# A change to a kernel

A Trainium2 kernel in raw Bass. Each change is traced through the code before it is run; then its result is given, and at the end why.

## The inputs

From the reference program:

~~~python
D_MODEL = 1024
BATCH = 1
SEQ = 256
DEPTH = 1
N_MIXERS = 2
RMS_EPS = 1e-6
GN_EPS = 1e-6
NEG_INF = -1e30
NSA_HEADS = 16
NSA_HEAD_DIM = 64
NSA_KV_GROUPS = 4
NSA_Q_PER_GROUP = NSA_HEADS // NSA_KV_GROUPS
NSA_WIDTH = NSA_HEADS * NSA_HEAD_DIM
NSA_KV_WIDTH = NSA_KV_GROUPS * NSA_HEAD_DIM
CMP_BLOCK = 32
CMP_STRIDE = 16
CMP_HIDDEN = 256
SLC_BLOCK = 64
SLC_TOPN = 16
SLC_Q_BLOCK = 32
WIN_SIZE = 512
WIN_Q_BLOCK = 128
FORCED_SCORE = 1e3
NSA_PROJ = NSA_WIDTH + 6 * NSA_KV_WIDTH + 3 * NSA_HEADS + 3 * NSA_WIDTH
REL_BUCKETS = 32
REL_MAX_DIST = 128
RET_HEADS = 4
RET_QK_DIM = 256
RET_V_DIM = 512
RET_QK_WIDTH = RET_HEADS * RET_QK_DIM
RET_WIDTH = RET_HEADS * RET_V_DIM
RET_CHUNK = 128
ROPE_BASE = 10000.0
RET_PROJ = 2 * RET_QK_WIDTH + 2 * RET_WIDTH
DEPTH_2 = 2
D_MIX = D_MODEL
SB_WIDTH = D_MIX // 2
CONV_WIDTH = D_MIX - SB_WIDTH
SB_HEAD_DIM = 64
SB_HEADS = SB_WIDTH // SB_HEAD_DIM
CONV_K = 3
Q_BLOCK = 128
D_FF = 7 * D_MODEL // 2
N_EXPERTS = 8
TOP_K = 2
def setup_inputs(seed=0):
    out = dict(first_inputs(seed))
    for name, value in second_inputs(seed + 1).items():
        if name != "x":
            out[name + "_2"] = value
    return out
def setup_inputs(seed=0):
    import zlib
    import numpy as np
    out = dict(_drawn_inputs(seed))
    spreads = {}
    factors = {'q_norm_g_2': 5.585,
     'k_norm_g_2': 4.736,
     'conv_b_2': 3.216,
     'attn_out_g_2': 2.892,
     'ple_norm_g_2': 81.075,
     'conv_out_g_2': 3.533,
     'ffn_norm_g_2': 4.069}
    for name, (base, spread) in spreads.items():
        noise = np.random.default_rng([zlib.crc32(name.encode()), seed]).standard_normal(out[name].shape)
        drawn = base * np.exp(spread * noise) if base else spread * noise
        out[name] = __import__('jax').numpy.asarray(drawn.astype(out[name].dtype))
    for name, factor in factors.items():
        out[name] = (out[name] * factor).astype(out[name].dtype)
    return out
~~~

## The kernel

This version passes the check below. Parts that the changes do not touch are left out, as marked.

~~~python
from contextlib import ExitStack
import numpy as np
import concourse.bass as bass
from concourse import mybir
F32 = mybir.dt.float32
F32R = mybir.dt.float32r
I32 = mybir.dt.int32
U32 = mybir.dt.uint32
ALU = mybir.AluOpType
ACT = mybir.ActivationFunctionType
AX = mybir.AxisListType.X
P = 128
S = 256
NT = S // P
D = 1024
KD = D // P
NB = 512
KU = 4
# ... lines 19 to 29 left out
FF = 3584
NFB = FF // NB
# ... lines 32 to 34 left out
SPL = 3
AHEAD = SPL - 1
UNITS_ROUND = 2 * NFB * 2 + FF // (KU * P) * 2
# ... lines 38 to 77 left out
    before = nsa + mix(0) + ffn("dense_w1_2", "dense_w3_2", "dense_w2_2") + ple(0) + mix(1)
    return before, ffn("moe_w1_2", "moe_w3_2", "moe_w2_2"), ple(1)
def first_unit_of():
    at, out = 0, {}
# ... lines 82 to 88 left out
def build(nc, t, out):
    U = first_unit_of()
    B = {}
# ... lines 92 to 95 left out
        B[name] = nblk
# ... lines 97 to 100 left out
    for name, n, units in (("kv_c", 1, 2), ("q", 2, 2), ("kv_s", 1, 2), ("kv_w", 1, 2), ("gate", 1, 1),
                           ("cmp", 2, 2), ("z", 6, 2), ("nsa_out", 2, 2), ("in0", 6, 2), ("o0", 4, 1),
                           ("ffn0", BLOCKS_ROUND, 2), ("in1", 6, 2), ("o1", 4, 1), ("ffn1", BLOCKS_ROUND, 2)):
# ... lines 104 to 109 left out
    before, per_round, after = weight_units()
    assert len(before) == U["ffn1"] and len(per_round) == UNITS_ROUND
    with ExitStack() as ctx:
        def sb(name, shape, dt=F32, scope=ctx):
            return scope.enter_context(nc.sbuf_tensor(name, shape, dt))
        def fill(name, used, scope=ctx):
            used = -(-used // 32) * 32
            if used % LINE:
                sb(name, [P, (LINE - used % LINE) // 4], scope=scope)
        fill("front", FRONT)
        raw = sb("raw", [P, RAW, KU * NB])
        whi = sb("whi", [P, SPL, KU * NB], F32R)
# ... lines 122 to 129 stand in the diff
            a, n = SMALL[name]
            return con[:, a:a + n]
        ident, ntri, nones, negm, stri, ones, place_ = (part("square")[:, i * P:(i + 1) * P] for i in range(7))
        keep = stri
        tril8, bdiag = part("tril"), part("diag")
        gains = part("gains").rearrange("p (i k) -> p i k", k=KD)
        ogain = part("ogain").rearrange("p (i k) -> p i k", k=KD)
        qkg = part("qkg").rearrange("p (i j) -> p i j", j=2)
        convw = part("convw").rearrange("p (i k j) -> p i k j", i=2, j=4)
        rw = part("rw").rearrange("p (k e) -> p k e", e=NE)
# ... lines 140 to 203 left out
        with ExitStack() as ff:
            gt = sb("gt", [P, NT, NB], scope=ff)
            ht = sb("ht", [P, NT, NB], scope=ff)
# ... lines 207 to 244 left out
        ps = ctx.enter_context(nc.psum_tensor("ps", [P, 8, NB], F32))
# ... lines 246 to 249 left out
        def sem(name, each_round=0):
            per[name] = each_round
            return ctx.enter_context(nc.semaphore(name))
        unit_loaded = [sem(f"unit_loaded{s}", 16 * UNITS_ROUND // RAW) for s in range(RAW)]
        high_done, low_done, half_used = (sem(n, 2 * UNITS_ROUND) for n in ("high_done", "low_done", "half_used"))
        banks_free = [sem(f"banks_free{i}", BLOCKS_ROUND // 2) for i in range(2)]
        hidden_turned, hidden_high, hidden_low = (
# ... lines 257 to 262 stand in the diff
        rows_cleared = sem("rows_cleared")
        rows_ready = sem("rows_ready")
        dispatched = sem("dispatched")
        rows_stored = [sem(f"rows_stored{half}", 16) for half in range(2)]
        xin_loaded = sem("xin_loaded", 16)
# ... lines 268 to 310 left out
        h_ready = sem("h_ready")
        first_gain_loaded = sem("first_gain_loaded")
        factor_diag_done = sem("factor_diag_done")
        factor_spread = sem("factor_spread")
        factor_copied = sem("factor_copied")
# ... lines 316 to 378 left out
        class Prog:
            def __init__(self):
                self.r, self.n, self.split, self.post = None, 0, 0, False
            def at(self, semaphore, n):
                k = per[semaphore.name]
                return n if self.r is None or not k else self.r * k + n
            def through(self, b):
                end = block_end[b] if not (self.post and b >= B["ple1"]) else U["ple1"] + last_ple_end[b - B["ple1"]]
                return self.at(half_used, 2 * end)
            def freed(self, b):
                count = len([x for x in range(b % 2, b + 1, 2) if x not in z_blocks])
                return self.at(banks_free[b % 2], count)
# ... lines 391 to 401 stand in the diff
        def turned(k, half, q):
            return 4 * (k - 1) + 2 * half + q + 1
        def normed(k, half, q):
            return 4 * (k - (k > 5)) + 2 * half + q + 1
        def tiles(half, q):
# ... lines 407 to 409 left out
        def mix_tile(j):
            return (j + KU) % KD
        def factor(T):
            return st[:, 8 + T:9 + T]
        def unit_columns(v, post):
            if (v >= U["ffn1"]) != post:
                return KU * NB if v >= U["o1"] else before[v][2] * before[v][4]
            _, _, nk, _, n = after[v - U["ffn1"]] if post else before[v]
            return nk * n
# ... lines 419 to 422 left out
        def _(sp):
            g = Prog()
            sp.dma_start(part("first"), t["small"][:, 0:FIRST]).then_inc(first_gain_loaded, 16)
# ... lines 426 to 428 left out
            def load(u, unit, e=None):
                n = unit[2] * unit[4]
                s = u % RAW
                if u >= RAW:
                    sp.wait_ge(low_done, g.at(low_done, 2 * (u - RAW + 1)))
# ... lines 434 to 440 left out
            def store(half, n, semaphore):
                sp.wait_ge(y_copied, g.at(y_copied, half + 1))
                sp.dma_start(y_dram[half][bass.ds(n, 1)].rearrange("a p n -> p (a n)"),
                             yo[:, half * NB:(half + 1) * NB]).then_inc(semaphore, 16)
            def round_loads(r, e):
                g.r = r
                for j, unit in enumerate(per_round):
# ... lines 448 to 451 left out
                    if j == 2 * NFB:
                        sp.wait_ge(dispatched, 64)
                        sp.wait_ge(gathered, g.at(gathered, 2))
                        sp.dma_start(xin[:], tokens_dram[bass.ds(r + 1, 1)].rearrange("a p d -> p (a d)"))\
                            .then_inc(xin_loaded, 16)
                for half in range(2):
                    sp.wait_ge(rows_stored[half], g.at(rows_stored[half], 16))
# ... lines 459 to 483 left out
        def _(pool):
            def small(semaphore, dst, src):
                pool.dma_start(dst, src).then_inc(semaphore, 16)
# ... lines 487 to 521 left out
            def fetch(k, T, half, dst, semaphore):
# ... lines 523 to 539 left out
            pool.tensor_tensor(h[:], h[:], y_low[:], ALU.add).then_inc(low_added, 1)
# ... lines 541 to 545 left out
        def _(act):
            g = Prog()
            def step(ins):
                g.n += 1
                ins.then_inc(act_step, 1)
                act.wait_ge(act_step, g.n)
            AC = nc.scalar.activation
            def split_to(u, then=None):
                while g.split <= u:
                    v = g.split
                    n = unit_columns(v, g.post)
                    act.wait_ge(unit_loaded[v % RAW], g.at(unit_loaded[v % RAW], 16 * (v // RAW + 1)))
                    for half in range(2):
                        if v >= SPL:
                            last = half if unit_columns(v - SPL, g.post) == n else 1
                            act.wait_ge(half_used, g.at(half_used, 2 * (v - SPL) + last + 1))
# ... lines 562 to 564 left out
                        AC(whi[:, v % SPL, c], raw[:, v % RAW, c], ACT.Copy).then_inc(high_done, 1)
# ... lines 566 to 579 left out
            def start_router(u):
# ... lines 581 to 584 left out
                AC(p_high_1[:], pt_in[:], ACT.Copy).then_inc(ph_done, 1)
                split_to(u + 1)
                for half in range(2):
                    b = B["o1"] + 2 + half
                    c = slice(half * NB, (half + 1) * NB)
                    for T in range(NT):
                        if half and T == 0:
                            act.wait_ge(h_row, 1)
                        else:
                            act.wait_ge(banks_free[b % 2], g.freed(b))
# ... lines 595 to 620 left out
            def flat(x):
                return x.rearrange("p a n -> p (a n)")
            def evac(b, dst, src=None, func=ACT.Copy):
                act.wait_ge(half_used, g.through(b))
                AC(dst, both(b) if src is None else src, func).then_inc(banks_free[b % 2], 1)
            def evac_scaled(b, k, dst, n=NB, func=ACT.Copy):
                act.wait_ge(half_used, g.through(b))
# ... lines 628 to 644 left out
            AC(revb[:], ps[0:NH, 4, 0:LREV], ACT.Copy).then_inc(rev_ready, 1)
            split_to(U["q"] + 1)
            b = B["kv_c"]
            act.wait_ge(half_used, g.through(b))
# ... lines 649 to 658 left out
            AC(xwh[:], xw[:], ACT.Copy).then_inc(window_high, 1)
            for i in range(2):
                split_to(U["kv_s"] + 2 * i + 3)
                b = B["kv_s"] + i
                act.wait_ge(half_used, g.through(b))
# ... lines 664 to 669 left out
                if i == 0:
                    act.wait_ge(q_turned, 1)
                    AC(flat(qT[:]), flat(ps[:, 4:8, :]), ACT.Copy).then_inc(qT_done, 1)
# ... lines 673 to 676 left out
            AC(kT[:].rearrange("p a g n -> p (a g n)"), flat(ps[:, 4:8, :]), ACT.Copy).then_inc(kT_done, 1)
# ... lines 678 to 685 left out
            def z_silu(n):
                b = B["z"] + n
                act.wait_ge(half_used, g.through(b))
# ... lines 689 to 696 left out
            def att(i):
# ... lines 698 to 700 left out
                nk = (T + 1) * P
                act.wait_ge(logits_done, i + 1)
                for r in range(RG):
                    ins = AC(sg[:, i % 2, r, 0:nk], sg[:, i % 2, r, 0:nk], ACT.Exp, scale=SC,
                             bias=ast_[:, i, 1, r:r + 1], accum_out=ast_[:, i, 2, r:r + 1])
                ins.then_inc(exp_done, 1)
            for kind, i in NSA_ORDER:
                if kind == "a":
                    att(i)
                elif kind == "s":
                    z_silu(i)
                elif kind == "z" and i % 2 == 0:
# ... lines 713 to 719 stand in the diff
                b = B["nsa_out"] + i
                c = slice(i * NB, (i + 1) * NB)
                split_to(U["in0"] + i)
                if i:
                    AC(st[:, 22:23], epst[:, 0:1], ACT.Sqrt)
                if i:
                    act.wait_ge(post_squares, 2)
                act.wait_ge(half_used, g.through(b))
                for T in range(NT):
                    o = (18 if i else 4) + T
                    if T:
                        act.wait_ge(post_product, i + 1)
                    ins = AC(zt[:, T, :], ps[:, pair(b) + T, :], ACT.Square, accum_out=st[:, o:o + 1])
                    ins.then_inc(post_squares, 1)
            act.wait_ge(post_squares, 4)
            act.wait_ge(post_summed, 1)
# ... lines 736 to 752 stand in the diff
            def expert(last_extra):
                ub, bb, fb = U["ffn1"], B["ffn1"], NFB
                def turn(f):
                    act.wait_ge(hidden_turned, g.at(hidden_turned, f + 1))
                    AC(mTh[:, f * KU:(f + 1) * KU, :], ps[:, 6 + f % 2, :].rearrange("p (k n) -> p k n", k=KU),
                       ACT.Copy).then_inc(hidden_high, 1)
                for f in range(NFB):
                    b = bb + 2 * f
                    split_to(ub + 4 * f + 1 + AHEAD)
                    act.wait_ge(half_used, g.through(b))
                    act.wait_ge(banks_free[(b - 1) % 2], g.freed(b - 1))
                    AC(gt[:, 0, :], ps[:, pair(b), :], ACT.Silu).then_inc(banks_free[b % 2], 1)
# ... lines 765 to 767 left out
                split_to(ub + 4 * NFB + 1 + AHEAD)
                turn(NFB - 1)
                split_to(ub + 4 * NFB + 5 + AHEAD)
                last_extra()
                def copy_result(half):
                    act.wait_ge(rows_stored[half], g.at(rows_stored[half], 16))
                    act.wait_ge(half_used, g.at(half_used, 2 * (U["ffn1"] + UNITS_ROUND - 1 + half)))
                    AC(yo[:, half * NB:(half + 1) * NB], ps[:, 4 + half, :], ACT.Copy).then_inc(y_copied, 1)
                split_to(ub + UNITS_ROUND - 1 + AHEAD, lambda: copy_result(0))
                copy_result(1)
            def mix(i):
# ... lines 779 to 785 left out
                for j in range(2):
                    split_to(iu + 2 * j + 1 + AHEAD)
                    evac_scaled(ib + j, 3 * i + 1, qk[:, j])
                    if j == 0:
                        act.wait_ge(factor_spread, 2 * i + 1)
                        AC(factor_cols, ps[:, 4, 0:S], ACT.Copy).then_inc(factor_copied, 1)
# ... lines 792 to 800 left out
                def log_part(hb):
# ... lines 802 to 807 left out
                    AC(spa[:], spa[:], ACT.Ln, bias=ones[:, 0:1]).then_inc(ln_done, 1)
# ... lines 809 to 821 left out
                act.wait_ge(banks_free[(ib + 5) % 2], g.freed(ib + 5))
# ... lines 823 to 847 left out
            def ple():
                ub, bb = U["ple0"], B["ple0"]
                start(3, ub)
                act.wait_ge(p_loaded, 16)
                AC(ptTh[:], pt_in[:], ACT.Copy).then_inc(ph_done, 1)
# ... lines 853 to 857 left out
            def last_ple():
                ub, bb = U["ple1"], B["ple1"]
# ... lines 860 to 870 left out
                for T in range(NT):
                    act.wait_ge(gate_row, T + 1)
                    AC(pg[:, 1, T], ps[:, pair(b) + T, :], ACT.Sigmoid, scale=factor(T)).then_inc(gate_row_made, 1)
# ... lines 874 to 884 left out
            def split_gathered(n):
                for half in range(2):
                    act.wait_ge(gathered, g.at(gathered, 2 * n + half + 1))
# ... lines 888 to 902 left out
        def _(dve):
            g = Prog()
            def step(ins):
                g.n += 1
                ins.then_inc(dve_step, 1)
                dve.wait_ge(dve_step, g.n)
            V = nc.vector
            def split_to(u):
                while g.split <= u:
                    v = g.split
                    n = unit_columns(v, g.post)
                    for half in range(2):
                        dve.wait_ge(high_done, g.at(high_done, 2 * v + half + 1))
                        c = slice(half * n // 2, (half + 1) * n // 2)
                        V.tensor_tensor(wlo[:, v % SPL, c], raw[:, v % RAW, c], whi[:, v % SPL, c].bitcast(F32),
                                        ALU.subtract).then_inc(low_done, 1)
# ... lines 919 to 1024 left out
            def att(i):
                if i < 16:
                    T, half = (i // 2) % 2, (i // 4) % 2
                    grp = 2 * half + i % 2
                    nk = (T + 1) * P
# ... lines 1030 to 1032 left out
                    for r in range(RG):
                        hh = grp * RG + r
                        bank = 4 + 2 * (i % 2) + r % 2
# ... lines 1036 to 1066 left out
            def z_product(n):
# ... lines 1068 to 1073 left out
                else:
                    step(V.tensor_tensor(ob[:, :, c], zt[:], ob[:, :, c], ALU.mult))
                    V.tensor_tensor(y[:, :, c], y[:, :, c], ob[:, :, c], ALU.add).then_inc(z_used, 1)
# ... lines 1077 to 1080 left out
            for kind, i in NSA_ORDER:
                if kind == "a":
                    att(i)
                elif kind == "y":
                    z_product(i)
                elif kind == "z" and i % 2 == 0:
# ... lines 1087 to 1095 stand in the diff
            for i in range(2):
                b = B["nsa_out"] + i
                c = slice(i * NB, (i + 1) * NB)
                split_to(U["in0"] + i)
                dve.wait_ge(half_used, g.through(b))
                for T in (1, 0):
                    if T == 0:
                        dve.wait_ge(post_squares, 2 * i + 1)
                    V.tensor_tensor(ob[:, T, c], ps[:, pair(b) + T, :], postg[:, c], ALU.mult)\
                        .then_inc(post_product if T else banks_free[b % 2], 1)
                if i == 0:
                    dve.wait_ge(post_squares, 2)
                    V.tensor_scalar(st[:, 4:6], st[:, 4:6], 1.0 / D, EPS, ALU.mult, ALU.add).then_inc(post_summed, 1)
            dve.wait_ge(post_product, 2)
            for b in (B["nsa_out"], B["nsa_out"] + 1):
                dve.wait_ge(banks_free[b % 2], g.freed(b))
            dve.wait_ge(post_root, 1)
            step(V.reciprocal(st[:, 10:12], st[:, 6:8]))
            for half in range(2):
                for q in range(2):
                    c = slice((half * KU + 2 * q) * P, (half * KU + 2 * q + 2) * P)
                    for T in range(NT):
                        ins = V.scalar_tensor_tensor(out=h[:, T, c], in0=ob[:, T, c], scalar=st[:, 10 + T:11 + T],
                                                     in1=h[:, T, c], op0=ALU.mult, op1=ALU.add)
                    ins.then_inc(h_ready, 1)
            def dense():
                ub, bb = U["ffn0"], B["ffn0"]
# ... lines 1123 to 1130 stand in the diff
                                    hTh[:, f * KU:(f + 1) * KU, :].bitcast(F32), ALU.subtract).then_inc(hidden_low, 1)
                for f in range(NFB):
                    split_to(ub + 4 * f + 1 + AHEAD)
                    b = bb + 2 * f
# ... lines 1135 to 1141 stand in the diff
                    b += 1
                    dve.wait_ge(gate_made, f + 1)
# ... lines 1144 to 1151 stand in the diff
                split_to(ub + UNITS_ROUND - 1)
                for j in range(2):
# ... lines 1154 to 1160 stand in the diff
                        turned_low(3, 0)
            def expert(extra):
                ub, bb = U["ffn1"], B["ffn1"]
                def turn(f):
                    dve.wait_ge(hidden_high, g.at(hidden_high, NFB + f + 1))
                    k = slice(f * KU, (f + 1) * KU)
                    V.tensor_tensor(mTl[:, k, :], ps[:, 6 + f % 2, :].rearrange("p (k n) -> p k n", k=KU),
                                    mTh[:, k, :].bitcast(F32), ALU.subtract).then_inc(hidden_low, 1)
                for f in range(NFB):
                    b = bb + 2 * f + 1
                    split_to(ub + 4 * f + 3 + AHEAD)
                    dve.wait_ge(half_used, g.through(b))
                    dve.wait_ge(banks_free[(b - 1) % 2], g.freed(b - 1))
                    V.tensor_tensor(ht[:, 0, :], gt[:, 0, :], ps[:, pair(b), :], ALU.mult)\
                        .then_inc(banks_free[b % 2], 1)
                    if f < NFB - 1:
                        split_to(ub + 4 * (f + 1) + 1 + AHEAD)
                        turn(f)
                split_to(ub + 4 * NFB + 1 + AHEAD)
                turn(NFB - 1)
                split_to(ub + 4 * NFB + 5 + AHEAD)
                extra()
                split_to(ub + UNITS_ROUND - 1 + AHEAD)
            def spread_factor(k, diagonal):
# ... lines 1185 to 1187 left out
                ins.then_inc(factor_diag_done, 1)
            def mix(i):
# ... lines 1190 to 1201 left out
                for j in range(2):
                    split_to(iu + 2 * j + 1 + AHEAD)
                    dve.wait_ge(banks_free[(ib + j) % 2], g.freed(ib + j))
# ... lines 1205 to 1219 left out
                dve.wait_ge(factor_copied, 2 * i + 1)
                step(V.tensor_tensor(factor_squares, factor_cols, factor_cols, ALU.mult))
                dve.wait_ge(banks_free[(ib + 3) % 2], g.freed(ib + 3))
# ... lines 1223 to 1239 left out
                dve.wait_ge(banks_free[(ib + 3) % 2], g.freed(ib + 3))
                dve.wait_ge(half_used, g.through(b))
# ... lines 1242 to 1244 left out
                dve.wait_ge(banks_free[b % 2], g.freed(b))
# ... lines 1246 to 1258 left out
                dve.wait_ge(half_used, g.through(b))
# ... lines 1260 to 1272 left out
                def add_part(b):
                    j = (b - B[f"o{i}"]) % 2
                    dve.wait_ge(half_used, g.through(b))
                    for T in range(NT):
                        c = slice(j * NB, (j + 1) * NB)
                        ins = V.scalar_tensor_tensor(out=h[:, T, c], in0=ps[:, pair(b) + T, :],
                                                     scalar=st[:, 28 + T:29 + T], in1=h[:, T, c], op0=ALU.mult,
                                                     op1=ALU.add)
                        if T == 0 and b == B["o1"] + 3:
                            ins.then_inc(h_row, 1)
                    ins.then_inc(banks_free[b % 2], 1)
# ... lines 1284 to 1286 left out
                V.tensor_copy(st[:, 24:26], ps[:, pair(B[f"o{i}"] + 1), 0:NT]).then_inc(conv_sums_copied, 1)
# ... lines 1288 to 1301 left out
                dve.wait_ge(banks_free[(B[f"o{i}"]) % 2], g.freed(B[f"o{i}"]))
                dve.wait_ge(banks_free[(B[f"o{i}"] + 1) % 2], g.freed(B[f"o{i}"] + 1))
# ... lines 1304 to 1321 left out
            def ple():
                ub, bb = U["ple0"], B["ple0"]
# ... lines 1324 to 1330 left out
                for j in range(2):
                    b = bb + 2 * j + 1
                    dve.wait_ge(banks_free[(b - 1) % 2], g.freed(b - 1))
                    dve.wait_ge(half_used, g.through(b))
# ... lines 1335 to 1338 left out
                    dve.wait_ge(banks_free[b % 2], g.freed(b))
                    c = slice(j * NB, (j + 1) * NB)
                    V.tensor_tensor(h[:, :, c], h[:, :, c], pm[:, 0], ALU.add).then_inc(h_half, 1)
# ... lines 1342 to 1352 left out
            def last_ple():
                ub, bb = U["ple1"], B["ple1"]
# ... lines 1355 to 1365 left out
                dve.wait_ge(banks_free[b % 2], g.freed(b))
                step(V.tensor_tensor(pm[:, 0], pm[:, 0], pg[:, 0], ALU.mult))
                V.tensor_tensor(h[:, :, 0:NB], h[:, :, 0:NB], pm[:, 0], ALU.add).then_inc(h_half, 1)
                for T in range(NT):
                    dve.wait_ge(gate_row_made, T + 1)
                    step(V.tensor_tensor(pm[:, 1, T], pm[:, 1, T], pg[:, 1, T], ALU.mult))
                    V.tensor_tensor(h[:, T, NB:D], h[:, T, NB:D], pm[:, 1, T], ALU.add).then_inc(h_last, 1)
# ... lines 1373 to 1460 left out
        def _(pe):
# ... lines 1462 to 1465 left out
            def split_view(u, nk, n):
                s = u % SPL
                return (whi[:, s, 0:nk * n].rearrange("p (k n) -> p k n", k=nk),
                        wlo[:, s, 0:nk * n].rearrange("p (k n) -> p k n", k=nk))
            def products(u, nk, n, hi, lo, k0, outs, first, last, middle=None, halves=(0, 1), norm=None):
                wh, wl = split_view(u, nk, n)
                for half in halves:
                    if half and middle:
                        middle()
                    ks = range(half * nk // 2, (half + 1) * nk // 2)
# ... lines 1476 to 1504 left out
            def block(u, b, hi, lo, kt=KD, n=NB, nt=NT, units=None, norm=None, between=None):
                bank = pair(b)
# ... lines 1507 to 1515 left out
            def start_block(b):
                back = b - 2 if b - 2 not in z_blocks else B["z"] - (2 if (b - B["z"]) % 2 == 0 else 1)
                if back >= 0:
                    pe.wait_ge(banks_free[back % 2], g.freed(back))
# ... lines 1520 to 1525 left out
            def turn_rows(k, half):
                if k in (2, 5):
# ... lines 1528 to 1530 left out
                    else:
                        pe.wait_ge(banks_free[b % 2], g.freed(b))
                elif k == 3:
                    pe.wait_ge(h_ready, 4 + half + 1)
# ... lines 1535 to 1543 left out
                for j, T in pairs:
                    if (k, half, j, T) == (5, 1, KU, 1):
                        pe.wait_ge(banks_free[b % 2], g.freed(b))
                    if k == 1 and j % 2 == 0 and T == 0:
                        pe.wait_ge(h_ready, j // 2 + 1)
# ... lines 1549 to 1563 left out
            pe.wait_ge(banks_free[(B["kv_c"]) % 2], g.freed(B["kv_c"]))
# ... lines 1565 to 1574 left out
            pe.wait_ge(banks_free[(B["q"]) % 2], g.freed(B["q"]))
            pe.wait_ge(banks_free[(B["q"] + 1) % 2], g.freed(B["q"] + 1))
# ... lines 1577 to 1580 left out
            pe.wait_ge(banks_free[(B["kv_s"]) % 2], g.freed(B["kv_s"]))
            pe.wait_ge(banks_free[(B["kv_w"]) % 2], g.freed(B["kv_w"]))
# ... lines 1583 to 1594 left out
            pe.wait_ge(banks_free[(B["cmp"]) % 2], g.freed(B["cmp"]))
            pe.wait_ge(banks_free[(B["cmp"] + 1) % 2], g.freed(B["cmp"] + 1))
# ... lines 1597 to 1645 left out
            def att(i):
# ... lines 1647 to 1660 left out
                if i < 16:
                    T, half, br = (i // 2) % 2, (i // 4) % 2, i // 8
                    grp = 2 * half + i % 2
                    nk = (T + 1) * P
# ... lines 1665 to 1706 left out
            def unit_T(u, b, v, norm=None):
                if v == 0:
                    start_block(b)
                wh, wl = split_view(u, KU, NB)
                for half in range(2):
                    if norm is not None and v == 0 and half:
                        turn_rows(norm, 1)
                    ks = range(half * KU // 2, (half + 1) * KU // 2)
                    pe.wait_ge(high_done, g.at(high_done, 2 * u + half + 1))
                    if norm is not None:
                        pe.wait_ge(xh_done, normed(norm, v, half))
                        for k in ks:
                            kk = v * KU + k
# ... lines 1720 to 1723 left out
                        pe.wait_ge(low_done, g.at(low_done, 2 * u + half + 1))
                        for k in ks:
                            kk = v * KU + k
                            for c in range(4):
                                o = ps[:, pair(b) + c // 2, (c % 2) * S:(c % 2 + 1) * S]
                                mm(o, wl[:, k, c * P:(c + 1) * P], xh[:, kk, :], start=False, stop=False,
                                   skip_group_check=True)
                        pe.wait_ge(xl_done, normed(norm, v, half))
                        for k in ks:
                            kk = v * KU + k
                            for c in range(4):
                                o = ps[:, pair(b) + c // 2, (c % 2) * S:(c % 2 + 1) * S]
                                ins = mm(o, wh[:, k, c * P:(c + 1) * P], xl[:, kk, :], start=False,
                                         stop=kk == KD - 1, skip_group_check=True)
                        ins.then_inc(half_used, 1)
                        continue
                    for k in ks:
                        kk = v * KU + k
                        for c in range(4):
                            o = ps[:, pair(b) + c // 2, (c % 2) * S:(c % 2 + 1) * S]
                            w_ = wh[:, k, c * P:(c + 1) * P]
                            mm(o, w_, xh[:, kk, :], start=kk == 0 and c % 2 == 0, stop=False, skip_group_check=True)
                            mm(o, w_, xl[:, kk, :], start=False, stop=False, skip_group_check=True)
                    pe.wait_ge(low_done, g.at(low_done, 2 * u + half + 1))
                    for k in ks:
                        kk = v * KU + k
                        for c in range(4):
                            o = ps[:, pair(b) + c // 2, (c % 2) * S:(c % 2 + 1) * S]
# ... lines 1752 to 1773 stand in the diff
                ub, bb = U["ffn1"], B["ffn1"]
                def turn_hidden(f):
                    pe.wait_ge(banks_free[(bb + 2 * f + 1) % 2], g.freed(bb + 2 * f + 1))
                    if f >= 2:
                        pe.wait_ge(hidden_low, g.at(hidden_low, NFB + f - 1))
                    for k in range(KU):
                        ins = turn(ps[:, 6 + f % 2, k * P:(k + 1) * P], ht[:, 0, k * P:(k + 1) * P])
                    ins.then_inc(hidden_turned, 1)
                def second_half():
                    pe.wait_ge(gather_low, g.at(gather_low, 2))
                for f in range(NFB):
                    block(ub + 4 * f, bb + 2 * f, *x, nt=1, between=second_half if f == 0 else None)
                    if f:
                        turn_hidden(f - 1)
                    block(ub + 4 * f + 2, bb + 2 * f + 1, *x, nt=1)
                u, nk = ub + 4 * NFB, FF // P
                for k0 in range(0, nk, KU):
                    if k0 == 0:
                        pe.wait_ge(hidden_low, g.at(hidden_low, 2 * NFB - 1))
                        pe.wait_ge(y_copied, g.at(y_copied, 2))
                    if k0 == KU:
                        turn_hidden(NFB - 1)
                    if k0 == 3 * KU:
                        extra()
                    if k0 == nk - KU:
                        pe.wait_ge(hidden_low, g.at(hidden_low, 2 * NFB))
# ... lines 1800 to 1802 left out
            def mix(i):
# ... lines 1804 to 1808 left out
                for j in range(3):
                    block(iu + 2 * j, ib + j, *X, norm=3 * i + 1 if j == 0 else None)
                    if j == 0:
                        pe.wait_ge(factor_diag_done, 2 * i + 1)
                        mm(ps[:, 4, 0:S], ones, factor_diag, start=True, stop=True).then_inc(factor_spread, 1)
                pe.wait_ge(qk_normed, 2 * i + 2)
                pe.wait_ge(factor_copied, 2 * i + 1)
# ... lines 1816 to 1832 left out
                def stick(hb):
                    pe.wait_ge(sp_done, 2 * i + hb + 1)
                    for a in range(4):
                        for o, w_, x in (((0, S), ntri, (0, S)), ((S, S + P), ntri, (S, S + P)),
                                         ((P, S), nones, (S, S + P)), ):
                            mm(ps[:, 4 + a, o[0]:o[1]], w_, spb[:, a, x[0]:x[1]], start=False, stop=False,
                               skip_group_check=True)
                        for c in (0, S):
                            ins = mm(ps[:, 4 + a, c:c + P], ident, negm, start=False, stop=c == S,
                                     skip_group_check=True)
# ... lines 1843 to 1870 left out
                unit_T(iu + 8, ib + 4, 0)
                unit_T(iu + 9, ib + 4, 1)
                unit_T(iu + 10, ib + 5, 0)
                stick(0)
                unit_T(iu + 11, ib + 5, 1)
# ... lines 1876 to 1878 left out
                sums(pair(B[f"o{i}"] + 1), KU)
# ... lines 1880 to 1887 left out
                project(2, (0,))
                pe.wait_ge(mix_squares, 2 * i + 2)
                pe.wait_ge(mixl_done, 2 * i + 2)
                sums(7, 0)
                project(2, (1,))
# ... lines 1893 to 1899 stand in the diff
                turn_rows(4, 0)
                block(ub + 5, bb + 3, tile_of(ptTh), tile_of(ptTl), kt=2)
            def keep_busy(n, u):
                for _ in range(n):
                    mm(ps[:, 5, :], order[:, 1, :], whi[:, u % SPL, 0:NB], start=True, stop=True)
            def last_ple():
                ub, bb = U["ple1"], B["ple1"]
                pe.wait_ge(pl_done, 2)
                for j in range(2):
                    block(ub + j, bb + j, tile_of(p_high_1), tile_of(p_low_1), kt=2)
                pe.wait_ge(high_done, g.at(high_done, 2 * (ub + 2) + 2))
                pe.wait_ge(y_copied, g.at(y_copied, 2))
                keep_busy(6, ub + 2)
                turn_rows(6, 0)
                block(ub + 2, bb + 2, *X, norm=6)
                b = bb + 3
                start_block(b)
                for T in range(NT):
                    o, rows = ps[:, pair(b) + T, :], slice(T * P, (T + 1) * P)
                    for u in (ub + 4, ub + 5):
                        wh, wl = split_view(u, KU, NB)
                        pe.wait_ge(high_done, g.at(high_done, 2 * u + 2))
                        for k in range(KU):
                            kk = (u - ub - 4) * KU + k
                            mm(o, xh[:, kk, rows], wh[:, k, :], start=kk == 0, stop=False)
                            mm(o, xl[:, kk, rows], wh[:, k, :], start=False, stop=False)
                        pe.wait_ge(low_done, g.at(low_done, 2 * u + 2))
                        for k in range(KU):
                            kk = (u - ub - 4) * KU + k
# ... lines 1929 to 1935 left out
            pe.wait_ge(high_done, 2 * U["ffn1"] + 2)
# ... lines 1937 to 1948 left out
            pe.wait_ge(banks_free[(B["o1"] + 2) % 2], g.freed(B["o1"] + 2))
            pe.wait_ge(banks_free[(B["o1"] + 3) % 2], g.freed(B["o1"] + 3))
# ... lines 1951 to 1957 left out
            def turn_tokens():
                pe.wait_ge(xin_loaded, g.at(xin_loaded, 16))
                pe.wait_ge(hidden_low, g.at(hidden_low, 2 * NFB))
# ... lines 1961 to 1976 left out
            with pe.Fori(0, rounds) as r:
                g.r = r
                pe.wait_ge(gather_low, g.at(gather_low, 1))
# ... lines 1980 to 2012 left out
def packed_weights(given):
    def unit(u):
        name, k0, nk, c0, n = u
# ... lines 2016 to 2018 left out
    before, per_round, after = weight_units()
# ... lines 2020 to 2024 left out
    for j, (name, k0, nk, c0, n) in enumerate(per_round):
# ... lines 2026 to 2089 left out
~~~

## The check

Each version is built for the chip and then run in the instruction-level simulator with its race detector on. The run must end, and the outputs must be finite and agree with the reference within bounds. A version can fail by a data race, a semaphore race, a deadlock, NaN or inf, wrong values, a read of memory that it has not written, or a refusal by the build. The simulator fills memory that was never written with NaN and refuses most reads of bytes that still belong to an earlier tile.

## Change 1, to the kernel above

~~~diff
--- before.py
+++ after.py
@@ -122,8 +122,8 @@
         wlo = sb("wlo", [P, SPL, KU * NB], F32R)
         h = sb("h", [P, NT, D])
         tok = sb("tok", [P, NT, D])
-        xh = sb("xh", [P, KD, S], F32R)
-        xl = sb("xl", [P, KD, S], F32R)
+        xx = sb("xx", [P, KD, 2, S], F32R)
+        xh, xl = xx[:, :, 0, :], xx[:, :, 1, :]
         con = sb("con", [P, SMALL_WORDS])
         fill("con_end", 4 * SMALL_WORDS)
         def part(name):
@@ -257,6 +257,9 @@
             sem(n, NFB) for n in ("hidden_turned", "hidden_high", "hidden_low"))
         act_step, dve_step = sem("act_step"), sem("dve_step")
         gate_made = sem("gate_made")
+        gate_scaled = sem("gate_scaled")
+        gate_part = sem("gate_part")
+        hidden_part = sem("hidden_part")
         hidden_made = sem("hidden_made")
         pick_done = sem("pick_done")
         zeros_set = sem("zeros_set")
@@ -391,11 +394,13 @@
         def pair(b):
             return 2 * (b % 2)
         dense_diag, dense_cols = tok[:, 0, 0:S], tok[:, 0, S:2 * S]
+        def wide(b):
+            return 4 * ((b - B["ffn0"]) % 2)
+        def dense_out(T, half):
+            return ps[:, 2 * half + T, :]
+        spread_place = ps[:, pair(B["ffn0"] + 1), 0:S]
         def turned_place(k, j):
-            if k == 3:
-                bank = 4 + j // KU + 2 * (j % KU // 2)
-            else:
-                bank = 4 + j // 2
+            bank = 4 + j // 2
             return ps[:, bank, (j % 2) * S:(j % 2 + 1) * S]
         def pv_place(j):
             return ps[:, 4 + 2 * j:6 + 2 * j, 3 * P:4 * P]
@@ -713,7 +718,8 @@
                     split_to(U["z"] + i // 2 + AHEAD)
             for half in range(2):
                 act.wait_ge(y_turned, half + 1)
-                AC(flat(xh[:, half * KU:(half + 1) * KU]), flat(ps[:, 4 + 2 * half:6 + 2 * half, :]), ACT.Copy)\
+                AC(xh[:, half * KU:(half + 1) * KU, :],
+                   ps[:, 4 + 2 * half:6 + 2 * half, :].rearrange("p b (k n) -> p (b k) n", n=S), ACT.Copy)\
                     .then_inc(yh_done, 1)
             split_to(U["nsa_out"] + 3)
             for i in range(2):
@@ -736,17 +742,25 @@
             for T in range(NT):
                 ins = AC(st[:, 6 + T:7 + T], st[:, 18 + T:19 + T], ACT.Sqrt, scale=1.0 / D, bias=st[:, 4 + T:5 + T])
             ins.then_inc(post_root, 1)
+            def copy_part(b, dst, free, n):
+                act.wait_ge(half_used, g.through(b))
+                if n:
+                    act.wait_ge(free, n)
+                return AC(dst[:].rearrange("p t n -> p (t n)").rearrange("p (k n) -> p k n", n=S),
+                          ps[:, wide(b):wide(b) + 4, S:2 * S], ACT.Copy)
             def dense():
                 ub, bb = U["ffn0"], B["ffn0"]
                 for f in range(NFB):
                     split_to(ub + 4 * f + 1 + AHEAD)
                     if f == 0:
                         act.wait_ge(factor_spread, 2)
-                        AC(dense_cols, ps[:, 4, 0:S], ACT.Copy).then_inc(factor_copied, 1)
-                    b = bb + 2 * f
-                    act.wait_ge(banks_free[b % 2], g.freed(b))
+                        AC(dense_cols, spread_place, ACT.Copy).then_inc(factor_copied, 1)
+                    if f:
+                        copy_part(b, gt, hidden_made, f).then_inc(gate_part, 1)
+                    act.wait_ge(gate_scaled, f + 1)
                     AC(gt[:], gt[:], ACT.Silu).then_inc(gate_made, 1)
                     split_to(ub + 4 * f + 3 + AHEAD)
+                    copy_part(b + 1, ht, hidden_low, f).then_inc(hidden_part, 1)
                     act.wait_ge(hidden_made, f + 1)
                     AC(flat(hTh[:, f * KU:(f + 1) * KU, :]), flat(ht[:]), ACT.Copy).then_inc(hidden_high, 1)
                 split_to(ub + UNITS_ROUND - 1)
@@ -1087,9 +1101,9 @@
                     split_to(U["z"] + i // 2 + AHEAD)
             for half in range(2):
                 dve.wait_ge(yh_done, half + 1)
-                V.tensor_tensor(xl[:, half * KU:(half + 1) * KU].rearrange("p k n -> p (k n)"),
-                                ps[:, 4 + 2 * half:6 + 2 * half, :].rearrange("p b n -> p (b n)"),
-                                xh[:, half * KU:(half + 1) * KU].rearrange("p k n -> p (k n)").bitcast(F32),
+                V.tensor_tensor(xl[:, half * KU:(half + 1) * KU, :],
+                                ps[:, 4 + 2 * half:6 + 2 * half, :].rearrange("p b (k n) -> p (b k) n", n=S),
+                                xh[:, half * KU:(half + 1) * KU, :].bitcast(F32),
                                 ALU.subtract).then_inc(yl_done, 1)
             split_to(U["nsa_out"] + 3)
             dve.wait_ge(postg_loaded, 16)
@@ -1123,8 +1137,9 @@
                 cols = dense_cols.unsqueeze(1).broadcast_to([P, 4, S])
                 gate_, hidden = (x[:].rearrange("p t n -> p (t n)").rearrange("p (k n) -> p k n", n=S)
                                  for x in (gt, ht))
-                def product(b):
-                    return ps[:, pair(b):pair(b) + 2, :].rearrange("p b (k n) -> p (b k) n", n=S)
+                def add_part(b, dst, part, n):
+                    dve.wait_ge(part, n)
+                    return V.tensor_tensor(dst, ps[:, wide(b):wide(b) + 4, 0:S], dst, ALU.add)
                 def low(f):
                     dve.wait_ge(hidden_high, f + 1)
                     V.tensor_tensor(hTl[:, f * KU:(f + 1) * KU, :], hidden,
@@ -1135,7 +1150,13 @@
                     if f == 0:
                         dve.wait_ge(factor_copied, 2)
                     dve.wait_ge(half_used, g.through(b))
-                    V.tensor_tensor(gate_, product(b), cols, ALU.mult).then_inc(banks_free[b % 2], 1)
+                    if f == 0:
+                        V.tensor_copy(gate_, ps[:, pair(b):pair(b) + 2, :].rearrange("p b (k n) -> p (b k) n", n=S))\
+                            .then_inc(banks_free[b % 2], 1)
+                    else:
+                        add_part(b, gate_, gate_part, f).then_inc(banks_free[b % 2], 1)
+                    dve.wait_ge(banks_free[b % 2], g.freed(b))
+                    V.tensor_tensor(gate_, gate_, cols, ALU.mult).then_inc(gate_scaled, 1)
                     if f:
                         low(f - 1)
                     split_to(ub + 4 * f + 3 + AHEAD)
@@ -1144,8 +1165,9 @@
                     dve.wait_ge(half_used, g.through(b))
                     if f:
                         dve.wait_ge(hidden_low, f)
-                    V.tensor_tensor(hidden, product(b), gate_, ALU.mult).then_inc(banks_free[b % 2], 1)
+                    add_part(b, hidden, hidden_part, f + 1).then_inc(banks_free[b % 2], 1)
                     dve.wait_ge(banks_free[b % 2], g.freed(b))
+                    step(V.tensor_tensor(hidden, hidden, gate_, ALU.mult))
                     V.tensor_tensor(hidden, hidden, cols, ALU.mult).then_inc(hidden_made, 1)
                 split_to(ub + 4 * NFB + 1 + AHEAD)
                 low(NFB - 1)
@@ -1154,7 +1176,7 @@
                     dve.wait_ge(half_used, 2 * (U["ple0"] - 1 + j))
                     c = slice(j * NB, (j + 1) * NB)
                     for T in range(NT):
-                        ins = V.tensor_tensor(h[:, T, c], h[:, T, c], ps[:, 4 + 2 * T + j, :], ALU.add)
+                        ins = V.tensor_tensor(h[:, T, c], h[:, T, c], dense_out(T, j), ALU.add)
                     ins.then_inc(h_ready, 1)
                     if j == 0:
                         split_to(U["ple0"])
@@ -1752,22 +1774,48 @@
                             ins = mm(o, wl[:, k, c * P:(c + 1) * P], xh[:, kk, :], start=False,
                                      stop=kk == KD - 1, skip_group_check=True)
                     ins.then_inc(half_used, 1)
+            def wide_unit(u, b, v):
+                if v == 0:
+                    start_block(b)
+                wh, wl = split_view(u, KU, NB)
+                for half in range(2):
+                    ks = range(half * KU // 2, (half + 1) * KU // 2)
+                    pe.wait_ge(high_done, g.at(high_done, 2 * u + half + 1))
+                    for k in ks:
+                        kk = v * KU + k
+                        for c in range(4):
+                            mm(ps[:, wide(b) + c, :], wh[:, k, c * P:(c + 1) * P],
+                               xx[:, kk].rearrange("p a n -> p (a n)"), start=kk == 0, stop=False,
+                               skip_group_check=True)
+                    pe.wait_ge(low_done, g.at(low_done, 2 * u + half + 1))
+                    for k in ks:
+                        kk = v * KU + k
+                        for c in range(4):
+                            ins = mm(ps[:, wide(b) + c, 0:S], wl[:, k, c * P:(c + 1) * P], xh[:, kk, :], start=False,
+                                     stop=kk == KD - 1, skip_group_check=True)
+                    ins.then_inc(half_used, 1)
             def dense():
                 ub, bb = U["ffn0"], B["ffn0"]
-                for b in range(2 * NFB):
+                for v in range(2):
+                    unit_T(ub + v, bb, v, norm=2)
+                pe.wait_ge(factor_diag_done, 2)
+                pe.wait_ge(banks_free[(bb - 1) % 2], g.freed(bb - 1))
+                mm(spread_place, ones, dense_diag, start=True, stop=True).then_inc(factor_spread, 1)
+                for b in range(1, 2 * NFB):
+                    if b == 2:
+                        pe.wait_ge(factor_copied, 2)
                     for v in range(2):
-                        unit_T(ub + 2 * b + v, bb + b, v, norm=2 if b == 0 else None)
-                    if b == 0:
-                        pe.wait_ge(factor_diag_done, 2)
-                        mm(ps[:, 4, 0:S], ones, dense_diag, start=True, stop=True).then_inc(factor_spread, 1)
+                        wide_unit(ub + 2 * b + v, bb + b, v)
                 u, nk = ub + 4 * NFB, FF // P
-                pe.wait_ge(factor_copied, 2)
+                pe.wait_ge(banks_free[bb % 2], g.freed(bb + 2 * NFB - 2))
                 for k0 in range(0, nk, KU):
                     pe.wait_ge(hidden_low, k0 // KU + 1)
                     for half in range(2):
                         last = k0 == nk - KU and half == 1
+                        if last:
+                            pe.wait_ge(banks_free[(bb + 1) % 2], g.freed(bb + 2 * NFB - 1))
                         products(u, KU, NB, tile_of(hTh), tile_of(hTl), k0,
-                                 [ps[:, 4 + 2 * T + half, :] for T in range(NT)], k0 == 0, k0 == nk - KU,
+                                 [dense_out(T, half) for T in range(NT)], k0 == 0, k0 == nk - KU,
                                  (lambda: turn_rows(3, 0)) if last else None)
                         u += 1
             def expert(x, hx, extra):
@@ -1893,7 +1941,9 @@
                 project(3, middle=lambda: turn_rows(3 * i + 2, 0))
             def ple():
                 ub, bb = U["ple0"], B["ple0"]
+                pe.wait_ge(h_ready, 4 + 1)
                 block(ub, bb, *X, norm=3)
+                pe.wait_ge(h_ready, 4 + 2)
                 pe.wait_ge(pl_done, 1)
                 block(ub + 2, bb + 1, tile_of(ptTh), tile_of(ptTl), kt=2)
                 block(ub + 3, bb + 2, *X)
~~~

### Trace

1. Hunks in order.
 - `xh`/`xl` become interleaved views of a single `xx` [P, KD, 2, S], same total size.
 - Three semaphores are added: `gate_scaled`, `gate_part`, `hidden_part`.
 - `wide`, `dense_out` and `spread_place` are new; `turned_place` loses its k == 3 case.
 - ACT's `xh` copy is reshaped.
 - ACT `dense` gains `copy_part` and loses two lines, `b = bb + 2 * f` and `act.wait_ge(banks_free[b % 2], g.freed(b))`.
 - DVE's `xl` subtract is reshaped.
 - DVE `dense` uses `add_part`, `gate_scaled` and an extra product; the residual add reads `dense_out`.
 - PE gains `wide_unit`, its `dense` is rewritten, and `ple` gains two `h_ready` waits.

2. Block numbers. The printed list gives kv_c 1, q 2, kv_s 1, kv_w 1, gate 1, cmp 2, z 6, nsa_out 2, in0 6, o0 4. If numbering starts at 0, nsa_out is 14 and 15, and ffn0 is 26. The numbering start is left out, but only differences matter for `wide`: ffn0 minus nsa_out is 2+6+4 = 12. The bank numbers below use 26 for ffn0. So block 26 has `pair` 0 (banks 0 and 1), and `spread_place` is bank 2. `wide(27)` is 4 (banks 4 to 7) and `wide(28)` is 0 (banks 0 to 3).

3. `xx` operand: does `xx[:, kk].rearrange("p a n -> p (a n)")` merge? In one k, a steps S and n steps 1, so it is 512 contiguous F32R elements. The output `ps[:, wide(b) + c, :]` is 512 fp32, exactly one bank, which the Trainium skill allows for a matmul. Columns 0:S take w·xh and S:2S take w·xl. Each of the four banks has a single start at kk == 0, so no second start clears an open group. The `wl` product then adds to 0:S. The arithmetic closes.

4. Are the turned rows in banks 4 to 7 still being read when block 27 writes there? Block 26 runs `unit_T(..., norm=2)`, which waits `xh_done` and `xl_done` at `normed(norm, v, half)` for all four parts. PE passes these before block 27, so ACT and DVE have finished with the turned rows. Closed by `pe.wait_ge(xl_done, normed(norm, v, half))`.

5. Spread into bank 2: PE waits `g.freed(bb - 1)`, block 25, the last user of banks 2 and 3. ACT reads it after `factor_spread` 2, and PE waits `factor_copied` 2 at its b == 2, before block 28 writes banks 0 to 3. Closed.

6. DVE release order: `add_part` waits on `part` and then reads columns 0:S, and its instruction increments `banks_free`. If ACT has copied S:2S of the same block before incrementing `part`, both readers precede the release, and they do not share a bank at one time. This depends on ACT passing the right block to `copy_part`.

7. ACT `dense`, traced for `b`. After the change the body has `ub, bb = U["ffn0"], B["ffn0"]`, then the loop, then `copy_part(b, gt, hidden_made, f)` and `copy_part(b + 1, ht, hidden_low, f)`. The only assignment to `b` in this function was the removed `b = bb + 2 * f`; the hunk is contiguous and shows no replacement. Does Python raise? The enclosing ACT function assigns `b = B["kv_c"]` and then `b = B["nsa_out"] + i` in its own body, so `b` resolves as a closure variable. The last printed assignment leaves B["nsa_out"] + 1 = 15. No printed later line at that level rebinds it; assignments inside other nested functions are local to them. No name error follows; a stale block number does.

8. Values with b = 15 on every trip. `wide(15)` is 4 * ((15 − 26) % 2) = 4 * 1 = 4, and `wide(16)` is 4 * ((16 − 26) % 2) = 0. So the gate copy reads banks 4 to 7 and the hidden copy reads banks 0 to 3, the reverse of what DVE adds. `act.wait_ge(half_used, g.through(15))` and `through(16)` name blocks long finished, so neither wait holds anything in this phase.

9. First trip, f = 0. ACT copies the factor, waits `gate_scaled` 1, does the Silu, and runs `split_to(ub + 5)`. That split reaches unit ub + 5 and therefore waits `half_used` for unit ub + 2 only. Then `copy_part(16, ht, hidden_low, 0)` reads banks 0 to 3, columns S:2S; with n = 0 the second wait is skipped.
 PE meanwhile finishes ub + 3 and reaches block 28. Its printed gates are `factor_copied` 2, `start_block(28)` = `freed(26)`, and `high_done` of unit ub + 4. The first was raised by ACT before the Silu. The second was raised by DVE before `gate_scaled`. ACT raised `high_done` for ub + 4 inside the same `split_to`, ahead of the copy.
 Block 28's matmuls write banks 0 to 3 in full, S:2S included.

10. Could something still order that read before the write? PE would need a semaphore raised at or after ACT's copy. `hidden_part` is waited only by DVE, which then releases block 27; PE waits for that release at block 29, after block 28. `low_done` for ub + 4 gates only the later `wl` products. PE's first matmuls of block 28 therefore have no edge from ACT's read, nor ACT's read from them. The accesses are TensorE writes and a ScalarE read of the same banks and quadrants, which the Trainium skill's PSUM page describes as a collision that the hardware does not arbitrate. This is an unordered pair on every schedule as far as a happens-before check goes.

11. Middle trip, f = 1. The gate copy waits `hidden_made` 1 and reads banks 4 to 7. `hidden_made` 1 comes after `freed(27)`, which is the release PE needs to start block 29 in banks 4 to 7. The read and those writes are again unordered. The last trip, f = 6, repeats the pattern: the hidden copy reads banks 0 to 3, to which the down projection's `dense_out` groups write after `freed(bb + 12)`.

12. Does it stall instead? `gate_part` and `hidden_part` are still raised, even too early, so DVE goes on; the swap creates no cycle. Values would also be wrong: ht at f = 0 gets leftovers of banks 0 to 3 instead of w·xl of block 27.

13. Remaining places. DVE's gate add and scaling are separated by `dve.wait_ge(banks_free[b % 2], g.freed(b))`, and the hidden product by `step`. `dense_out(T, half)` uses banks 0 to 3, started after `freed(bb + 12)`. `turn_rows(3, 0)` in banks 4 and 5 follows the wait on `freed(bb + 13)`. These close, given correct ACT copies.

14. Weighing. The dropped `b = bb + 2 * f` makes ACT's copies take stale blocks without effective waits. The first consequence is ACT reading banks 0 to 3 against block 28's matmuls with nothing between them. Wrong values come behind it, since the race detector meets the pair during the run, before outputs are compared. Forecast: a data race in PSUM.

Verdict before the run: it fails with a data race (chance of passing: 3 in 100).

### Result

The version failed with a data race.

~~~text
PsumBankConflict: PSUM bank conflict (core 0): PE WRITE(ps) and the earlier Activation READ(ps) both use PSUM bank 0, partitions 0-31, and nothing orders them: the earlier instruction is Activation instruction #290 and engine PE is only synchronized with Activation instructions through #286.
Prior Instruction I-1714 : ACT Activation wait:S[half_used]>=66 out=[dt.float32@ht_set:[[1024, 128], [1, 1024]]] in=[dt.float32@ps_set+256:[[4096, 128], [512, 4], [1, 256]], 0, 1, 0] func=ActivationFunctionType.Copy  update:S[hidden_part]++1
Current Instruction I-6959 :  PE Matmult wait:S[high_done]>=103 out=[dt.float32@ps_set:[[4096, 128], [1, 512]]] in=[dt.float32r@xx_set:[[4096, 128], [1, 512]], dt.float32r@whi_set:[[6144, 128], [1, 128]]] start_tensor_calc=True stop_tensor_calc=False tile_size=(128, 128) tile_position=(0, 0) 
~~~

## Trying a fix

Steps 7 to 10 found it. The stale `b` is 15: ACT #290 waits `half_used` 66, the end of block 16, and reads `ps_set+256`, banks 0 to 3. PE's `high_done` 103 is block 28's first write. ACT needs its loop's own block number.

~~~diff
--- before.py
+++ after.py
@@ -756,4 +756,5 @@
                         act.wait_ge(factor_spread, 2)
                         AC(dense_cols, spread_place, ACT.Copy).then_inc(factor_copied, 1)
+                    b = bb + 2 * f
                     if f:
                         copy_part(b, gt, hidden_made, f).then_inc(gate_part, 1)
~~~

The hidden copy of f = 0 now waits for block 27 and reads banks 4 to 7; DVE frees them after `hidden_part`, before block 29 writes. Gate copies match banks 0 to 3 likewise. The new real waits form no cycle: `low(f - 1)` raises `hidden_low` before DVE waits for `hidden_part`, and each split's units precede their block. What remains is a fault hidden behind this one, in left-out users of `xh`, `xl` or the turned rows; the printed edges close, so a pass is likely. Chance of passing: 88 in 100.

The patched version passed the check.

The run confirms that restoring `b = bb + 2 * f` clears the conflict and that the wide products, both copies and the moved down projection pass together, though no hunk was tested alone; the patched version was not run on a chip. The patch cures the fault and gives up nothing of the change. "each split's units precede their block" is wrong: the split before a gate copy ends at `ub + 4 * f + 3`, two units past that block. It makes no cycle, because with `SPL` slots it waits for the use of units only through `ub + 4 * f`, the block's first.

## Why change 1 failed

The rule is Python's: a nested function that assigns no `b` reads the enclosing function's `b`, with the value it holds at the call. Both the banks in `wide(b)` and the count in `g.through(b)` come from it, so a stale block also empties the wait. Before the change, `b = bb + 2 * f` stood in the loop, and past the factor copy ACT's `dense` touched only SBUF.

A chip would be harmed too: the copies take the wrong banks, so values are wrong whatever the timing, and the PSUM page says a TensorE write against a ScalarE read of one bank and quadrant is not arbitrated (not run).

The trace in hindsight. Step 7 decided it by asking where `b` comes from, and step 9 reached the very pair in the message. The deciding steps 7 to 10 hold. The result bears out step 7's closure reading, since the kernel built and ran to the conflict. Step 2's numbering from 0 was an assumption; with it, the units through block 16 come to 33, and twice that is the count in the message. Block 28's first unit comes to 51, whose first half needs 2 · 51 + 1 = 103. The wrong values of step 12 were never reached, but the patched version's outputs agree with the reference, so that fault is gone as well.

To carry over. When a change deletes the only assignment of a name in a nested Python function that still uses the name below, look for an outer variable of that name: if one is bound at the call, Python raises no name error and takes its value, and whatever is derived from it, here both the bank and the semaphore count, can go wrong.
